# A change to a kernel

A Trainium2 kernel in Tile. Each change is traced through the code before it is run; then its result is given, and at the end why.

## The inputs

From the reference program:

~~~python
D_MODEL = 1024
BATCH = 1
SEQ = 256
DEPTH = 2
GRID_W = 64
CTX_LEN = 256
N_EVEN = (DEPTH + 1) // 2
N_ODD = DEPTH // 2
H_A = 4
DK_A = 128
DV_A = 128
H_B = 4
DK_B = 64
DV_B = 128
CONV_W = 3
CHUNK = 32
MIX_W = H_A * DV_A + H_B * DV_B
N_HEADS_C = 8
N_KV_C = 2
GROUP_C = N_HEADS_C // N_KV_C
HEAD_DIM = 128
AXIS_DIM = HEAD_DIM // 2
Q_BLOCK = 128
ROPE_THETA = 10000.0
D_QKV_C = (N_HEADS_C + 2 * N_KV_C) * HEAD_DIM
D_FF = ((8 * D_MODEL // 3 + 255) // 256) * 256
AB_SPLIT = (H_A * DK_A, H_A * DV_A, H_A * DV_A, H_A * DK_A, H_A * DK_A,
            2 * H_B * DK_B, H_B * DV_B, H_B * DV_B, 4 * H_B)
D_AB_IN = sum(AB_SPLIT)
CHUNK_2 = 64
N_MIXERS = 2
N_CONV_LAYERS = (DEPTH + 1) // 2
N_GDN_LAYERS = DEPTH // 2
CONV_WIDTH = 3
GDN_HEADS = 8
GDN_HEAD_DIM = D_MODEL // GDN_HEADS
GDN_QK_DIM = GDN_HEADS * GDN_HEAD_DIM
GDN_V_DIM = GDN_HEADS * GDN_HEAD_DIM
GDN_CONV_WIDTH = 4
GDN_IN_DIM = 2 * GDN_QK_DIM + 2 * GDN_V_DIM + 2 * GDN_HEADS
N_GROUPS = 8
TOP_K = 2
def setup_inputs(seed=0):
    out = dict(first_inputs(seed))
    for name, value in second_inputs(seed + 1).items():
        if name != "x":
            out[name + "_2"] = value
    return out
def setup_inputs(seed=0):
    import zlib
    import numpy as np
    out = dict(_drawn_inputs(seed))
    spreads = {}
    factors = {'hgrn_lb': 3.114,
     'ab_out_g': 4.707,
     'attn_qk_g': 8.0,
     'gdn_norm_w_2': 32.196,
     'moe_group_b_2': 4.625,
     'moe_expert_b_2': 13.532}
    for name, (base, spread) in spreads.items():
        noise = np.random.default_rng([zlib.crc32(name.encode()), seed]).standard_normal(out[name].shape)
        drawn = base * np.exp(spread * noise) if base else spread * noise
        out[name] = __import__('jax').numpy.asarray(drawn.astype(out[name].dtype))
    for name, factor in factors.items():
        out[name] = (out[name] * factor).astype(out[name].dtype)
    return out
~~~

## The kernel

This version passes the check below. Parts that the changes do not touch are left out, as marked.

~~~python
import math
from contextlib import ExitStack
import numpy as np
import concourse.bass as bass
import concourse.tile as tile
from concourse import mybir
from concourse._compat import with_exitstack
FT = mybir.dt.float32
BF = mybir.dt.bfloat16
FR = mybir.dt.float32r
I32 = mybir.dt.int32
AF = mybir.ActivationFunctionType
OP = mybir.AluOpType
AX = mybir.AxisListType
PSUM = bass.MemoryType.PSUM
D = 1024
KD = 8
DFF = 2816
NCH = DFF // 128
EPS = 1e-6
CTX, LAT = 0, 1
def bc(ap, axis, n):
    a = ap.unsqueeze(axis)
    shape = list(a.shape)
    shape[axis] = n
    return a.to_broadcast(shape)
def rev(ap):
    return ap.rearrange("p (s t) -> p s t", s=2)[:, :, ::-1]
def seq(ap):
    return ap.rearrange("p (s t) -> p s t", s=2)
class Net:
    NR2 = 6
    def __init__(self, ctx, tc, P):
        self.ctx, self.tc, self.nc, self.P = ctx, tc, tc.nc, P
        nc = self.nc
        self.flip = 0
        self.const = ctx.enter_context(tc.tile_pool(name="const", bufs=1))
        self.wk = ctx.enter_context(tc.tile_pool(name="wk", bufs=2))
        self.ps = ctx.enter_context(tc.tile_pool(name="ps", bufs=1, space=PSUM))
        self.ring = None
        self.Xl = self.const.tile([128, 2, 1024], FT, name="Xl")
        self.X = [self.Xl[:, 0, :], self.Xl[:, 1, :]]
        self.set_banks(A=(0, 1, 2, 3), B=(0, 1, 2, 3), Y=(4, 5, 6, 7), F=(4, 5, 6, 7))
        self.setup()
    def pool(self, st, name, bufs=1):
        return st.enter_context(self.tc.tile_pool(name=name, bufs=bufs, reuse_waits="tile"))
    def bank(self, group, shape, dt=FT):
        banks = self.banks[group]
        i = banks.pop(0)
        banks.append(i)
        return self.ps.tile(list(shape), dt, name=f"b{i}", tag=f"b{i}", bufs=1)
    def set_banks(self, **groups):
        self.banks = {k: list(v) for k, v in groups.items()}
    def A(self, shape=(128, 512), dt=FT):
        return self.bank("A", shape, dt)
    def B(self, shape=(128, 512), dt=FT):
        return self.bank("B", shape, dt)
    def Y(self, shape=(128, 512), dt=FT):
        return self.bank("Y", shape, dt)
    def F(self, shape=(128, 512), dt=FT):
        return self.bank("F", shape, dt)
    def slab(self):
        return self.ring.tile([128, self.slab_n], FT, name="slab", tag="slab")
    def open_ring(self, st, n, bufs):
        self.slab_n, self.nring = n, bufs
        self.ring = self.pool(st, "ring", bufs)
    def open_hi(self, st, bufs=3):
        self.whi = self.pool(st, "whi", bufs)
    def wsplit(self, x):
        hl = [self.whi.tile([128, 1024], FR, name=n, tag=n) for n in ("whi", "wlo")]
        return self.split(x, *[t.rearrange("p (a b) -> p a b", a=x.shape[1]) for t in hl])
    def split(self, x, hi, lo):
        self.act(hi, x, AF.Copy)
        self.nc.vector.tensor_tensor(lo, x, hi.bitcast(FT), op=OP.subtract)
        return hi, lo
    def mm3(self, out, l, r, start=True, stop=True):
        self.mm(out, l[0], r[0], start=start, stop=False)
        self.mm(out, l[0], r[1], start=False, stop=False)
        self.mm(out, l[1], r[0], start=False, stop=stop)
    def load_cols(self, view, c0, n):
        m = self.slab_n // 8
        for a in range(c0, c0 + n, m):
            w = self.slab().rearrange("p (k n) -> p k n", k=8)
            e = min(m, c0 + n - a)
            self.dma(w[:, :, :e], view[:, :, a:a + e])
            for b in range(0, e, 256):
                yield w[:, :, b:b + 256]
    def cols256(self, view, c0, n):
        for w in self.load_cols(view, c0, n):
            p = [self.wsplit(w[:, 4 * i:4 * i + 4]) for i in range(2)]
            yield lambda k, p=p: [v[:, k % 4] for v in p[k // 4]]
    def cols128(self, view, c0, n):
        for w in self.load_cols(view, c0, n):
            for i in range(2):
                p = self.wsplit(w[:, :, 128 * i:128 * i + 128])
                yield lambda k, p=p: [v[:, k] for v in p]
    def out_weights(self, view, nch):
        m = self.slab_n // 1024
        for a in range(0, nch, m):
            w = self.slab().rearrange("p (k n) -> p k n", k=m)
# ... lines 101 to 104 left out
    def dma(self, out, in_):
        self.nc.sync.dma_start(out=out, in_=in_)
    def mm(self, out, lhsT, rhs, start=True, stop=True, **kw):
        self.nc.tensor.matmul(out, lhsT, rhs, start=start, stop=stop, skip_group_check=True, **kw)
# ... lines 109 to 111 left out
    def act(self, out, in_, f, **kw):
        self.nc.scalar.activation(out, in_, f, **kw)
    def copy(self, out, in_):
        self.flip ^= 1
        if self.flip:
            self.act(out, in_, AF.Copy)
        else:
            self.nc.vector.tensor_copy(out, in_)
# ... lines 120 to 125 left out
    def tt(self, out, a, b, op, eng=None):
        (eng or self.nc.vector).tensor_tensor(out, a, b, op=op)
    def stt(self, out, in0, s, in1, op0, op1, **kw):
        self.nc.vector.scalar_tensor_tensor(out, in0, s, in1, op0=op0, op1=op1, **kw)
# ... lines 130 to 135 left out
    def setup(self):
        nc, P, c = self.nc, self.P, self.const
# ... lines 138 to 147 left out
        self.ones = c.tile([128, 128], FT, name="ones")
# ... lines 149 to 166 left out
    def silu_cols(self, conds, name):
        nc = self.nc
        cs = self.const.tile([128, 8, 32], FT, name=name)
        nc.vector.memset(cs, 0.0)
        for i, cvec in enumerate(conds):
            t = self.col8(self.wk, cvec, f"cvec{i}")
            s = self.wk.tile([128, 8], FT, name="csig", tag="csig")
            self.act(s, t, AF.Sigmoid)
            nc.vector.tensor_mul(cs[:, :, i], s, t)
        return cs
    def ada_new(self, name, nc_, b):
        t = self.const.tile([128, nc_, 6, 8], FT, name=name)
        bt = self.const.tile([128, 6, 8], FT, name=name + "b")
        self.dma(bt, b.rearrange("(m p k) -> p m k", m=6, k=8))
        return t, bt
# ... lines 182 to 209 stand in the diff
        for kq in range(4):
            self.tr(pt[:, kq, :], row.rearrange("q (p k) -> q k p", k=4)[:, kq, :])
        ptv = pt.rearrange("p k (m g r) -> p m g k r", m=2, g=2)
        for cnd in range(ncond):
            nc.vector.tensor_tensor(
                a[:, cnd, m0:m0 + 2, :].rearrange("p m (g k) -> p m g k", g=2), ptv[:, :, :, :, cnd],
                bt[:, m0:m0 + 2, :].rearrange("p m (g k) -> p m g k", g=2), op=OP.add)
        yield
    def mod_cols(self, pool, adaT, g, which, cnd, name):
        t = pool.tile([128, 8], FT, name=name, tag=name)
        a = adaT[0]
        self.stt(t, a[:, cnd, which + 1, :], 1.0, g, OP.add, OP.mult)
        return t, a[:, cnd, which, :]
    def gate_bc(self, pool, adaT, g, which, cnd, name):
        nc = self.nc
        gc = self.wk.tile([128, 8], FT, name="gcol", tag="gcol")
        nc.vector.tensor_mul(gc, adaT[0][:, cnd, which, :], g)
        out = pool.tile([128, 1024], FT, name=name, tag=name)
        ov = out.rearrange("t (p k) -> t k p", k=8)
        for hf in range(2):
            dg = self.wk.tile([128, 4, 128], FT, name="diag", tag="diag", bufs=1)
            nc.vector.tensor_tensor(dg, bc(self.ident, 1, 4), bc(gc[:, 4 * hf:4 * hf + 4], 2, 128), op=OP.mult)
            p = self.A((128, 4, 128))
            self.mm(p.rearrange("p a b -> p (a b)"), self.ones, dg.rearrange("p a b -> p (a b)"))
            self.copy(ov[:, 4 * hf:4 * hf + 4, :], p)
        return out
    def norm_scale(self, x, xn):
        nc = self.nc
        ssq = self.wk.tile([128, 1], FT, name="ssq", tag="ssq", bufs=4)
        self.act(xn.rearrange("t k p -> t (k p)"), x, AF.Square, accum_out=ssq)
        rs = self.rstd(ssq, D)
        nc.vector.tensor_scalar(xn, x.rearrange("t (p k) -> t k p", k=8), rs[:, 0:1], None, op0=OP.mult)
    def norm_T(self, pool, x, A, B, hT, t0, xn=None, f32=None):
        nc = self.nc
        if xn is None:
            xn = pool.tile([128, 8, 128], FT, name="xn", tag="xn", bufs=2)
        self.norm_scale(x, xn)
        for k4 in range(2):
            p = self.A((128, 4, 128))
            for j in range(4):
                self.tr(p[:, j, :], xn[:, 4 * k4 + j, :])
            ks = slice(4 * k4, 4 * k4 + 4)
            if f32 is None:
                t = pool.tile([128, 4, 128], FT, name="nt", tag="nt", bufs=2)
            else:
                t = f32[:, ks, t0:t0 + 128]
            for j in range(4):
                k = 4 * k4 + j
                self.affine(t[:, j], p[:, j, :], A[:, k:k + 1], B[:, k:k + 1])
            if f32 is None:
                hi, lo = hT[0][:, ks, t0:t0 + 128], hT[1][:, ks, t0:t0 + 128]
                self.act(hi, t, AF.Copy)
                nc.vector.tensor_tensor(lo, t, hi.bitcast(FT), op=OP.subtract)
    def resid(self, X, b, y, gb):
# ... lines 264 to 268 left out
        s = self.wk.tile([128, 1], FT, name="ssum", tag="ssum", bufs=4)
        nc.vector.tensor_add(s, ssq[:, 0:1], ssq[:, 1:2])
        rs = self.rstd(s, D)
        for h in range(2):
            sl = slice(h * 512, (h + 1) * 512)
            self.stt(tmp[:, sl], y[h], rs[:, 0:1], gb[:, sl], OP.mult, OP.mult)
            nc.vector.tensor_add(X[b][:, sl], X[b][:, sl], tmp[:, sl])
    def new_hT(self, pool, T, name):
        return tuple(pool.tile([128, 8, T], FR, name=f"{name}{i}", tag=f"{name}{i}") for i in range(2))
    def proj_tok(self, out, hT, b, w):
        for k in range(KD):
            self.mm3(out, [h[:, k, b * 128:(b + 1) * 128] for h in hT], w(k), start=(k == 0), stop=(k == KD - 1))
# ... lines 281 to 287 stand in the diff
                self.mm3(ys[bi][h], [a[:, ch % 2, bi * 128:(bi + 1) * 128] for a in l],
                         [v[:, h * 512:(h + 1) * 512] for v in w], start=(ch == 0), stop=(ch == nch - 1))
        tail = []
        for ch, w in enumerate(self.out_weights(view, nch)):
            if ch % 2 == 0:
                l = lhs(ch // 2)
            if ch < nch - 2:
                for bi in range(len(blks)):
# ... lines 296 to 371 stand in the diff
        lf, F, on = self.log1p(pg_, e, [64, 512], "fg")
        self.stt(lf, x, 0.0, lf, OP.min, OP.subtract)
        nat = [(pl if i == 1 else pg_).tile([64, 512], FT, name=f"nat{i}") for i in range(3)]
        nc.gpsimd.memset(on, 1.0)
        nc.vector.tensor_tensor_scan(F, on, lf, 0.0, op0=OP.mult, op1=OP.add)
        u = ig
        nc.vector.tensor_sub(u, ig, F)
        M = x
        nc.vector.tensor_tensor_scan(M, on, u, 0.0, op0=OP.mult, op1=OP.max)
        em = e
# ... lines 382 to 393 stand in the diff
        qz = pl.tile([128, 4, 512], FT, name="qz")
        nc.gpsimd.memset(qz, 0.0)
        kT = pl.tile([128, 2, 512], FT, name="kTb")
        for c, wp in enumerate(self.cols128(w_in, 2560, 512)):
            p = self.A((128, 2, 256))
            for t in range(2):
                self.proj_feat(p[:, t], wp, hT, slice(256 * t, 256 * t + 256))
            sg_ = pc.tile([128, 512], FT, name="cvx", tag="cvx", bufs=2)
            y = pc.tile([128, 2, 256], FT, name="cvy", tag="cvy", bufs=2)
            w = lambda j: self.abc[:, j * 4 + c:j * 4 + c + 1]
            self.act(y, p, AF.Copy, scale=w(1))
            self.stt(y[:, :, 1:], p[:, :, :255], w(0), y[:, :, 1:], OP.mult, OP.add)
# ... lines 406 to 411 stand in the diff
                    self.stt(qz[r, 2 * c + hh, :], yf[r], 0.125, sg_[r], OP.mult, OP.mult)
            else:
                nc.vector.tensor_mul(kT[:, c - 2, :], yf, sg_)
        vb = pl.tile([128, 4, 4, 129], FT, name="vb")
        nc.gpsimd.memset(vb[:, :, :, 128:129], 1.0)
        for i, wp in enumerate(self.cols256(w_in, 3072, 512)):
            for b in range(4):
# ... lines 419 to 424 stand in the diff
               [(0, 0, 1), (0, 2, 4), (1, 0, 4), (2, 2, 3), (3, 2, 4)])
        for h in range(4):
            W = [pw.tile([128, 10, 128], FT, name=f"W{d}", tag="W") for d in range(2)]
            at = [{}, {}]
            for d in range(2):
                r = 32 * d + h
                pm = self.B()
                self.mm(pm, self.ident[:64, r:r + 1].to_broadcast([64, 128]), nat[1])
                n = 0
                for s, t0, t1 in use[d]:
                    m = t1 - t0
                    wv = W[d][:, n:n + m, :].rearrange("p a b -> p (a b)")
                    self.act(wv, pm[:, t0 * 128:t1 * 128], AF.Exp, scale=-1.0, bias=ucol[:, s, r:r + 1])
                    for t in range(t0, t1):
                        at[d][s, t] = n + t - t0
                        if t == s:
                            sgn = 1 if d == 0 else -1
                            nc.gpsimd.affine_select(W[d][:, n + t - t0, :], W[d][:, n + t - t0, :],
                                                    pattern=[[sgn, 128]], compare_op=OP.is_ge, fill=0.0,
                                                    base=0, channel_multiplier=-sgn)
# ... lines 445 to 455 left out
            for t in range(4):
                p = self.Y((128, 2, 256))
# ... lines 458 to 462 left out
                den = wk.tile([128, 2], FT, name="den", tag="den", bufs=4)
                self.act(den, p[:, :, 128], AF.Abs)
                nc.vector.tensor_tensor(den, den, ecol[:, t, h:64:32], op=OP.max)
                nc.vector.reciprocal(den, den)
                oo = o[:, t, 4 + h, :]
                nc.vector.tensor_scalar(oo, p[:, 0, 0:128], den[:, 0:1], None, op0=OP.mult)
# ... lines 469 to 486 stand in the diff
        self.set_banks(A=(0, 1), B=(2, 3), K=(4, 5), Y=(6, 7))
        pl = self.pool(st, "hg", 2)
        p1 = self.pool(st, "hg1")
# ... lines 490 to 519 left out
        for hp in range(2):
# ... lines 521 to 552 left out
    def hgrn_core(self, pl, h, d, pz, q, v, vm, am, po, lb, oml, rstf):
        nc = self.nc
        T = lambda nm, n=512: pl.tile([128, n], FT, name=nm, tag=nm)
# ... lines 556 to 558 left out
        lf, kk = T("lf"), T("kk")
        self.act(lf, pz, AF.Sigmoid)
        self.act(kk, pz, AF.Sigmoid, scale=-1.0)
        self.act(lf, lf, AF.Ln, scale=omc, bias=lbc)
        nc.gpsimd.tensor_scalar(kk, kk, omc, None, op0=OP.mult)
# ... lines 564 to 630 left out
        nc, P = self.nc, self.P
        pl = self.pool(st, "abo")
        self.set_banks(A=(0, 1, 2, 3), Y=(4, 5, 6, 7), F=(3,))
# ... lines 634 to 641 left out
        for i, c0 in enumerate((1024, 3584)):
# ... lines 643 to 666 left out
    def mixer_c(self, st, hT, X, gb):
        nc, P = self.nc, self.P
        pl = self.pool(st, "at")
        self.set_banks(A=(0, 1, 2), B=(3, 4, 5), Y=(6, 7))
        wv = P["attn_w_qkv"][0].rearrange("(p k) n -> p k n", k=8)
        cs = pl.tile([128, 2, 2, 64], FT, name="rope")
# ... lines 673 to 675 left out
        self.dma(qg, bass.AP(tensor=g_.tensor, offset=g_.offset, ap=[[0, 128], [128, 2], [1, 128]]))
# ... lines 677 to 732 left out
        for g in range(2):
            for b in range(2):
# ... lines 735 to 749 left out
                po = self.Y((128, 4, 128))
# ... lines 751 to 758 left out
        self.set_banks(A=(0, 1, 2, 3), Y=(4, 5, 6, 7), F=(0, 1, 2, 3))
        self.out_pass(P["attn_w_out"][0].rearrange("(k p) n -> p k n", p=128), 8,
                      lambda i: [t[:, 2 * i:2 * i + 2] for t in oT], (2, 3), X, gb)
    def dump(self, X):
        for b in range(4):
            self.dma(self.P["y"][b * 128:(b + 1) * 128, :], X[b])
    def block1(self):
        nc, P = self.nc, self.P
        stop = P.get("stop")
        with ExitStack() as st:
# ... lines 769 to 773 left out
            self.dma(Xc, P["ctx"][0].rearrange("(b t) d -> t b d", t=128))
            self.dma(self.Xl, P["x"][0].rearrange("(b t) d -> t b d", t=128))
            self.cs1 = self.silu_cols([P["c_ctx"], P["c"][0]], "cs1")
            self.ada1 = [self.ada_new(f"ada1_{l}", 2, P["ada_b"][l]) for l in range(2)]
# ... lines 778 to 792 stand in the diff
                    try:
                        next(fills[0])
                        begun[0] = True
                        n -= 1
# ... lines 797 to 803 stand in the diff
                        A, B = self.mod_cols(self.wk, a, ng[:, l, j], 3 * j // 2, c, f"mA{c}")
                        for i in range(2):
                            self.norm_T(tp, X[2 * c + i], A, B, hT, 256 * (c - base) + 128 * i)
# ... lines 807 to 844 stand in the diff
            s = width - 1 - k
            self.stt(y[:, s:], x[:, :256 - s], cols(k), y[:, s:], OP.mult, OP.add)
    def mixer_conv(self, st, hT, gb):
        nc, P = self.nc, self.P
        pl = self.pool(st, "cv", 2)
# ... lines 850 to 852 left out
        self.set_banks(A=(0, 1, 2, 3), Y=(4, 5, 6, 7))
        wv = P["conv_in_w_2"][0].rearrange("(p k) n -> p k n", k=8)
        mT = p1.tile([128, 8, 256], FT, name="mT")
        for s in range(4):
            ws = [self.cols128(wv, g * 1024 + s * 256, 256) for g in (1, 2, 0)]
            for c in range(2):
                wp = [next(w) for w in ws]
                ch = 2 * s + c
# ... lines 861 to 873 left out
    def out_proj(self, pl, aT, w, gb):
        def lhs(i):
            hl = [pl.tile([128, 2, 256], FR, name=f"a{j}", tag=f"a{j}") for j in range(2)]
            return self.split(aT[:, 2 * i:2 * i + 2, :], *hl)
        self.out_pass(w.rearrange("(k p) n -> p k n", p=128), 8, lhs, (0, 1), self.X, gb)
    def mixer_gdn(self, st, norm, gb):
        nc, P, wk = self.nc, self.P, self.wk
        p1 = self.pool(st, "gd1")
        ph = self.pool(st, "gdh")
        hT = self.new_hT(ph, 256, "hT")
        self.open_ring(st, 4096, 3)
        self.open_hi(st, 2)
        self.set_banks(A=(0, 1, 2, 3), B=(4, 5), Y=(6, 7))
# ... lines 887 to 889 left out
        wv = P["gdn_in_w_2"][0].rearrange("(p k) n -> p k n", k=8)
# ... lines 891 to 893 left out
        for i, nm in enumerate(("gdn_a_log_2", "gdn_dt_bias_2")):
# ... lines 895 to 899 left out
        ws = self.wsplit(wbx)
# ... lines 901 to 914 left out
        sp, _, _ = self.log1p(p1, e, [128, 2, 8], "sp")
# ... lines 916 to 923 left out
        pg = self.A((128, 2, 256))
# ... lines 925 to 990 left out
        pl = self.pool(sj, "gd", 2)
        self.set_banks(A=(0, 1, 2, 3, 4, 5), Y=(6, 7))
# ... lines 993 to 995 left out
        for hg in range(2):
# ... lines 997 to 1061 left out
            for c in range(2):
                col = lambda t, h4: t[:, c * 8 + 4 * hg + h4:c * 8 + 4 * hg + h4 + 1]
                R = vb[:, :, c, :]
# ... lines 1065 to 1080 left out
                po = self.Y((128, 4, 128))
# ... lines 1082 to 1099 left out
        self.set_banks(A=(0, 1, 2, 3), Y=(4, 5, 6, 7))
        self.out_proj(self.pool(st, "gdo", 2), oT, P["gdn_out_w_2"][0], gb)
    def first_max(self, v, n, nm):
        nc, pl = self.nc, self.rt
        m = pl.tile([128, 2], FT, name=nm + "m")
        nc.vector.reduce_max(m, v, axis=AX.X)
        eq = pl.tile([128, 2, n], FT, name=nm + "e")
        nc.vector.tensor_tensor(eq, v, bc(m, 2, n), op=OP.is_equal)
        nc.vector.tensor_tensor(eq, eq, bc(self.desc, 1, 2), op=OP.mult)
        t = pl.tile([128, 2], FT, name=nm + "t")
        nc.vector.reduce_max(t, eq, axis=AX.X)
        oh = pl.tile([128, 2, n], FT, name=nm + "o")
# ... lines 1112 to 1135 stand in the diff
        xn = p1.tile([128, 2, 8, 128], FT, name="xnm")
# ... lines 1137 to 1143 stand in the diff
            for k in range(KD):
                self.mm(pr[:, b, :73], hT[:, k, b * 128:(b + 1) * 128], rw[:, k, :], start=False, stop=(k == KD - 1))
        R = lambda nm, *s: rt.tile([128, *s], FT, name=nm)
        lg = R("lg", 2, 73)
        nc.vector.tensor_copy(lg, pr[:, :, :73])
        oh, gm = self.first_max(lg[:, :, 0:8], 8, "g")
        ge, ps = R("ge", 2, 8), R("psel", 2)
        nc.vector.tensor_tensor(ge, lg[:, :, 0:8], bc(gm, 2, 8), op=OP.subtract)
        self.act(ge, ge, AF.Exp)
        nc.vector.reduce_sum(ps, ge, axis=AX.X)
        nc.vector.reciprocal(ps, ps)
        pe, els = R("pe", 2, 8, 8), R("els", 2, 8)
        nc.vector.tensor_tensor(pe, lg[:, :, 8:72].rearrange("t b (g e) -> t b g e", g=8), bc(oh, 3, 8), op=OP.mult)
# ... lines 1157 to 1213 left out
        ps = self.A((128, 2, 128))
# ... lines 1215 to 1218 left out
        wg = P["moe_w_gate_2"][l].rearrange("e (p k) n -> p e k n", k=8)
# ... lines 1220 to 1222 left out
            def f():
                v = self.slab().rearrange("p (e g k n) -> p e g k n", e=4, g=2, k=2)
                for i, w in enumerate((wg, wu)):
                    self.dma(v[:, :, i].rearrange("p e k n -> p e (k n)"),
                             w[:, 4 * g:4 * g + 4, 2 * s:2 * s + 2, :].rearrange("p e k n -> p e (k n)"))
                return v
            return f
        def dn_loader(g, s):
            def f():
                v = self.slab().rearrange("p (e c n) -> p e c n", e=2, c=2)
                self.dma(v.rearrange("p e c n -> p e (c n)"),
                         wd[:, 4 * g + 2 * s:4 * g + 2 * s + 2].rearrange("p e c n -> p e (c n)"))
                return v
            return f
        def sh_loader(i):
            def f():
                v = self.slab()[:, :3072].rearrange("p (g k n) -> p g k n", g=3, k=8)
                for j, nm in enumerate(("shared_w_gate_2", "shared_w_up_2")):
                    self.dma(v[:, j], P[nm][l].rearrange("(p k) n -> p k n", k=8)[:, :, 128 * i:128 * i + 128])
                self.dma(v[:, 2].rearrange("p a b -> p (a b)"), P["shared_w_down_2"][l][128 * i:128 * i + 128, :])
                return v
# ... lines 1244 to 1335 left out
    def overflow(self, tab, os_, g1, g2, xn, A, B, wg, wu, wd, Yacc):
        nc, tc = self.nc, self.tc
        with ExitStack() as st:
            pl = self.pool(st, "ovf")
            n = nc.values_load(tab[0:1, 0:1], min_val=0, max_val=15)
            with tc.For_i(0, n, 1) as i:
# ... lines 1342 to 1364 left out
                pg = self.A()
# ... lines 1366 to 1381 left out
                for hf in range(2):
                    sl = slice(hf * 512, (hf + 1) * 512)
                    py = self.A()
                    for c in range(2):
                        self.mm(py[:32, :], hdT[:, c, :], d[:, c, sl], start=(c == 0), stop=(c == 1))
                    nc.vector.tensor_copy(ysb[:, sl], py[:32, :])
                    for b in range(2):
                        self.mm(Yacc[b][hf], gT[:, b, :], ysb[:, sl], start=False, stop=False)
                nc.vector.tensor_scalar(os_, os_, -32.0, None, op0=OP.add)
    def prep2(self):
        nc, P = self.nc, self.P
        self.cs2 = self.silu_cols([P["c_2"][0]], "cs2")
        self.ada2 = [self.ada_new(f"ada2_{l}", 1, P["ada_b_2"][l]) for l in range(2)]
        self.ng2 = self.const.tile([128, 2, 4, 8], FT, name="ng2")
        self.dma(self.ng2, P["norm_w_2"].rearrange("l j (p k) -> p l j k", k=8))
# ... lines 1397 to 1403 stand in the diff
        self.ones_b = c.tile([128, 128], BF, name="ones_b")
        nc.vector.memset(self.ones_b, 1.0)
        self.iota0 = c.tile([128, 32], FT, name="iota0")
        nc.gpsimd.iota(self.iota0, pattern=[[1, 32]], base=0, channel_multiplier=0, allow_small_or_imprecise_dtypes=True)
        self.iota1 = c.tile([128, 32], FT, name="iota1")
# ... lines 1409 to 1416 stand in the diff
            stop = P.get("stop")
            for l in range(2):
                a = self.ada2[l]
                def norm(pool, hT):
                    A, B = self.mod_cols(self.wk, a, self.ng2[:, l, 0], 0, 0, "mA1")
                    with ExitStack() as s3:
                        tp = self.pool(s3, "xn")
                        for b in range(2):
                            self.norm_T(tp, self.X[b], A, B, hT, 128 * b)
                with ExitStack() as s2:
                    hp = self.pool(s2, "h5")
                    gb = self.gate_bc(hp, a, self.ng2[:, l, 1], 2, 0, "gb1")
                    if l == 0:
                        hT = self.new_hT(hp, 256, "hT")
                        norm(hp, hT)
                        self.mixer_conv(s2, hT, gb)
                    else:
                        self.mixer_gdn(s2, lambda hT: norm(hp, hT), gb)
                if stop == 5 + 2 * l:
                    return
                with ExitStack() as s2:
                    hp = self.pool(s2, "h6")
                    A, B = self.mod_cols(self.wk, a, self.ng2[:, l, 2], 3, 0, "mA1")
                    gb = self.gate_bc(hp, a, self.ng2[:, l, 3], 5, 0, "gb1")
# ... lines 1441 to 1443 left out
def host_consts():
# ... lines 1445 to 1456 left out
    T, axis = 256, 64
# ... lines 1458 to 1479 left out
    arrays, P = {}, {}
# ... lines 1481 to 1484 left out
        P[name] = nc.dram_tensor(f"in_{name}_dram", a.shape, mybir.dt.from_np(a.dtype), kind="ExternalInput").ap()
# ... lines 1486 to 1490 left out
~~~

## The check

Each version is built for the chip and then run in the instruction-level simulator with its race detector on. The run must end, and the outputs must be finite and agree with the reference within bounds. A version can fail by a data race, a semaphore race, a deadlock, NaN or inf, wrong values, a read of memory that it has not written, or a refusal by the build. The simulator fills memory that was never written with NaN and refuses most reads of bytes that still belong to an earlier tile. Tile gives a tile its slot at its first write; tiles of one tag take their slots in the order in which the code first writes them, while other ready work may be reordered; a deadlock over slots is found when the kernel is built. The race detector takes semaphore waits and drains, with what follows from them, as order. Queue order serves between TensorE's matmuls and transposes, except in the row-tile case below; on another engine it does not order a compute instruction's write after an earlier compute instruction's read, whatever the distance. It also counts as data races, when nothing orders them, two engines on one PSUM bank and 32-partition quadrant, reads included; two matmuls from different row tiles of one tiling mode into one bank and quadrant; and two Pool instructions in which different Q7 cores both read or both write the same 16 partitions, the cores being counted from each operand's start partition. A wait on an engine's compute instruction covers its earlier compute instructions. Most reads of SBUF or PSUM bytes last written under another tensor's name are refused, padding included.

## Change 1, to the kernel above

~~~diff
--- before.py
+++ after.py
@@ -182,28 +182,48 @@
     def ada_pair(self, *a):
         for _ in self.ada_steps(*a):
             pass
+    def open_ada(self, st, bufs):
+        self.aring = self.pool(st, "ada", bufs)
+    def ada_slab(self, w, k, m):
+        s = self.aring.tile([128, 2, 1024], FT, name="aslab", tag="aslab")
+        self.dma(s, w.rearrange("(p k) (m n) -> p k m n", k=8, m=6)[:, k:k + 2, m, :])
+        return s
+    def ada_sums(self, adaT, w, cs, m, ncond):
+        nc = self.nc
+        a, bt = adaT
+        acc = [self.aring.tile([128, 1024], FT, name="acc", tag="acc", bufs=2) for _ in range(ncond)]
+        for k in range(0, 8, 2):
+            s = self.ada_slab(w, k, m)
+            for j in range(2):
+                for i in range(ncond):
+                    c = cs[:, k + j, i:i + 1]
+                    if k + j == 0:
+                        nc.vector.tensor_scalar(acc[i], s[:, j], c, None, op0=OP.mult)
+                    else:
+                        self.stt(acc[i], s[:, j], c, acc[i], OP.mult, OP.add)
+            if k < 6:
+                yield
+        p = self.F((128, 2, 8))
+        for i in range(ncond):
+            for k in range(8):
+                self.mm(p[:, i, k:k + 1], acc[i].rearrange("q (p k) -> q k p", k=8)[:, k, :], self.ones[:, 0:1])
+        nc.vector.tensor_tensor(a[:, :ncond, m, :], p[:, :ncond], bc(bt[:, m, :], 1, ncond), op=OP.add)
+        yield
     def ada_steps(self, adaT, w, cs, m0, ncond):
         nc = self.nc
         a, bt = adaT
         pg = self.F()
-        nk = self.slab_n // 1024
-        wv = w.rearrange("(p h k) n -> p h k n", h=8 // nk, k=nk)
-        for kh in range(8 // nk):
-            sl = []
-            for mi in range(2):
-                s = self.slab()
-                v = s.rearrange("p (k n) -> p k n", k=nk)
-                self.dma(v, wv[:, kh, :, (m0 + mi) * 1024:(m0 + mi + 1) * 1024])
-                sl.append(v)
-            for k in range(nk):
-                kk = kh * nk + k
+        for kh in range(0, 8, 2):
+            sl = [self.ada_slab(w, kh, m0 + mi) for mi in range(2)]
+            for k in range(2):
                 for mi in range(2):
                     for gq in range(2):
                         j = 2 * mi + gq
                         rhs = sl[mi][:, k, :].rearrange("q (p k) -> q p k", k=8)[:, :, gq * 4:gq * 4 + 4]
-                        self.mm(pg[32 * j:32 * j + 32, :], cs[:, kk, :], rhs, start=(kk == 0), stop=(kk == 7),
+                        self.mm(pg[32 * j:32 * j + 32, :], cs[:, kh + k, :], rhs, start=(kh + k == 0), stop=(kh + k == 7),
                                 tile_position=(0, 32 * j))
-            yield
+            if kh < 6:
+                yield
         row = self.wk.tile([128, 512], FT, name="adarow", tag="adarow", bufs=1)
         nc.vector.tensor_copy(row, pg)
         pt = self.F((128, 4, 128))
@@ -281,7 +301,7 @@
     def proj_feat(self, out, w, hT, t=slice(None)):
         for k in range(KD):
             self.mm3(out, w(k), [h[:, k, t] for h in hT], start=(k == 0), stop=(k == KD - 1))
-    def out_pass(self, view, nch, lhs, blks, X, gb):
+    def out_pass(self, view, nch, lhs, blks, X, gb, fill=None):
         ys = [[self.Y(), self.Y()] for _ in blks]
         def mul(bi, ch, l, w):
             for h in range(2):
@@ -296,76 +316,92 @@
                     mul(bi, ch, l, w)
             else:
                 tail.append((ch, l, w))
+            if fill:
+                fill(ch)
         for bi, b in enumerate(blks):
             for t in tail:
                 mul(bi, *t)
             self.resid(X, b, ys[bi], gb)
-    def ffn(self, st, w_in, w_out, hT, halves, X, gbs, fill):
+    def ffn(self, w_in, w_out, norm, halves, X, gates, fill, in_steps, out_steps):
         nc = self.nc
-        pool = self.pool(st, "ffn")
         T = 256 * len(halves)
-        hid = pool.tile([128, NCH, T], FT, name="hid")
-        wv = w_in.rearrange("(p k) (g n) -> p k g n", k=8, g=2)
-        ws = [self.load_cols(wv[:, :, g, :], 0, DFF) for g in range(2)]
-        for s in range(NCH // 2):
-            w2 = [next(w) for w in ws]
-            for c in range(2):
-                w = [self.wsplit(v[:, :, 128 * c:128 * c + 128]) for v in w2]
-                w = [lambda k, p=p: [v[:, k] for v in p] for p in w]
-                pg, pu = self.A(), self.A()
-                for t in range(len(halves)):
-                    tt = slice(256 * t, 256 * t + 256)
-                    self.proj_feat(pg[:, tt], w[0], hT, tt)
-                    self.proj_feat(pu[:, tt], w[1], hT, tt)
-                sg = pool.tile([128, T], FT, name="sg", tag="sg", bufs=2)
-                self.act(sg, pg[:, :T], AF.Silu)
-                nc.vector.tensor_mul(hid[:, 2 * s + c, :], sg, pu[:, :T])
-                fill()
-        fill(0)
-        for t, blks in enumerate(halves):
-            def lhs(i):
-                hl = [pool.tile([128, 2, 256], FR, name=f"hid{j}", tag=f"hid{j}", bufs=2) for j in range(2)]
-                return self.split(hid[:, 2 * i:2 * i + 2, 256 * t:256 * t + 256], *hl)
-            self.out_pass(w_out.rearrange("(c p) n -> p c n", p=128), NCH, lhs, blks, X, gbs[t])
+        def every(steps):
+            def f(i):
+                n = int((i + 1) * steps) - int(i * steps)
+                if n:
+                    fill(n)
+            return f
+        with ExitStack() as st:
+            pool = self.pool(st, "ffn")
+            hid = pool.tile([128, NCH, T], FT, name="hid")
+            self.open_ada(st, 3)
+            wv = w_in.rearrange("(p k) (g n) -> p k g n", k=8, g=2)
+            ws = [self.load_cols(wv[:, :, g, :], 0, DFF) for g in range(2)]
+            with ExitStack() as s2:
+                self.set_banks(A=(0, 1, 2, 3), F=(4, 5, 6, 7))
+                hT = self.new_hT(self.pool(s2, "ffx"), T, "hT")
+                norm(hT)
+                pg = self.pool(s2, "ffg", 2)
+                for s in range(NCH // 2):
+                    w2 = [next(w) for w in ws]
+                    for c in range(2):
+                        w = [self.wsplit(v[:, :, 128 * c:128 * c + 128]) for v in w2]
+                        w = [lambda k, p=p: [v[:, k] for v in p] for p in w]
+                        ps = [self.A() for _ in range(2)]
+                        for t in range(len(halves)):
+                            tt = slice(256 * t, 256 * t + 256)
+                            for i in range(2):
+                                self.proj_feat(ps[i][:, tt], w[i], hT, tt)
+                        sg = pg.tile([128, T], FT, name="sg", tag="sg")
+                        self.act(sg, ps[0][:, :T], AF.Silu)
+                        nc.vector.tensor_mul(hid[:, 2 * s + c, :], sg, ps[1][:, :T])
+                        every(in_steps)(2 * s + c)
+            self.set_banks(A=(0, 1, 2, 3), F=(0, 1, 2, 3), Y=(4, 5, 6, 7))
+            po = self.pool(st, "ffo", 2)
+            gbs = gates(po)
+            for t, blks in enumerate(halves):
+                def lhs(i):
+                    hl = [po.tile([128, 2, 256], FR, name=f"hid{j}", tag=f"hid{j}") for j in range(2)]
+                    return self.split(hid[:, 2 * i:2 * i + 2, 256 * t:256 * t + 256], *hl)
+                self.out_pass(w_out.rearrange("(c p) n -> p c n", p=128), NCH, lhs, blks, X, gbs[t], every(out_steps))
+            fill(0)
     def mixer_ab(self, st, hT, X, gates, fill):
         nc, P = self.nc, self.P
         w_in = P["ab_w_in"][0].rearrange("(p k) n -> p k n", k=8)
         op_ = self.pool(st, "ab_o")
         o = op_.tile([128, 4, 8, 128], FT, name="ab_o")
         with ExitStack() as s2:
-            self.mlstm(s2, w_in, hT, o)
-        fill(10)
+            self.mlstm(s2, w_in, hT, o, fill)
         with ExitStack() as s2:
             self.hgrn(s2, w_in, hT, o)
         pg = self.pool(st, "ab_g")
         self.ab_out(st, w_in, hT, o, X, gates(pg))
-    def mlstm(self, st, w_in, hT, o):
+    def mlstm(self, st, w_in, hT, o, fill):
         nc, P, wk = self.nc, self.P, self.wk
         self.set_banks(A=(0, 1), B=(2, 3, 4), Y=(5, 6), F=(7,))
         pl = self.pool(st, "ml")
         sg = ExitStack()
+        self.open_ada(sg, 2)
         pg_, pc = self.pool(sg, "mlg"), self.pool(sg, "mlc", 2)
         wr = pg_.tile([128, 8, 16], FT, name="wbg")
         self.dma(wr, w_in[:, :, 4096:4112])
-        wg = pg_.tile([128, 8, 128], FT, name="wbgx")
-        nc.gpsimd.memset(wg, 0.0)
-        gb = pg_.tile([1, 128], FT, name="gbrow")
-        nc.vector.memset(gb, 0.0)
+        ws = [pg_.tile([128, 8, 128], FR, name=f"wbg{i}") for i in range(2)]
+        gb = pg_.tile([128, 1], FT, name="gbcol")
+        nc.gpsimd.memset(gb, 0.0)
+        zero = pg_.tile([128, 128], FT, name="zero")
+        nc.gpsimd.memset(zero, 0.0)
+        for t in ws:
+            nc.gpsimd.tensor_copy(t, bc(zero, 1, 8))
         for src, dst in ((0, 0), (2, 32), (1, 64), (3, 96)):
-            nc.gpsimd.tensor_copy(wg[:, :, dst:dst + 4], wr[:, :, 4 * src:4 * src + 4])
-            self.dma(gb[:, dst:dst + 4], P["ab_gate_b"][0, src:src + 1, :])
-        one = pg_.tile([1, 512], FT, name="one_row")
-        nc.vector.memset(one, 1.0)
-        pg = self.A()
-        ws = self.split(wg, *[pg_.tile([128, 8, 128], FR, name=f"wbg{i}") for i in range(2)])
-        self.mm(pg, gb, one, start=True, stop=False)
-        for k in range(KD):
-            self.mm3(pg, [v[:, k, :] for v in ws], [h[:, k, :] for h in hT], start=False, stop=(k == KD - 1))
+            self.split(wr[:, :, 4 * src:4 * src + 4], *[t[:, :, dst:dst + 4] for t in ws])
+            self.dma(gb[dst:dst + 4, :], P["ab_gate_b"][0, src:src + 1, :].rearrange("o h -> h o"))
+        pg = self.B()
+        self.proj_feat(pg, lambda k: [v[:, k] for v in ws], hT)
         ig = pg_.tile([64, 512], FT, name="ig")
         x = pg_.tile([64, 512], FT, name="fgx")
         for dst, r in ((ig, 0), (x, 64)):
-            nc.vector.tensor_copy(dst[0:32, :], pg[r:r + 32, :])
-            nc.vector.tensor_copy(seq(dst[32:64, :]), rev(pg[r + 32:r + 64, :]))
+            nc.vector.tensor_scalar(dst[0:32, :], pg[r:r + 32, :], gb[r:r + 32, :], None, op0=OP.add)
+            nc.vector.tensor_scalar(seq(dst[32:64, :]), rev(pg[r + 32:r + 64, :]), gb[r + 32:r + 64, :], None, op0=OP.add)
         e = pg_.tile([64, 512], FT, name="fge")
         self.act(e, x, AF.Abs)
         self.act(e, e, AF.Exp, scale=-1.0)
@@ -382,12 +418,12 @@
         nc.vector.tensor_add(em, F, M)
         self.act(em, em, AF.Exp, scale=-1.0)
         for i, t in enumerate((u, M, em)):
-            nc.gpsimd.tensor_copy(nat[i][0:32, :], t[0:32, :])
-            nc.gpsimd.tensor_copy(seq(nat[i][32:64, :]), rev(t[32:64, :]))
+            self.copy(nat[i][0:32, :], t[0:32, :])
+            self.copy(seq(nat[i][32:64, :]), rev(t[32:64, :]))
         ucol = pl.tile([128, 4, 64], FT, name="ucol")
         ecol = pl.tile([128, 4, 64], FT, name="ecol")
         for i, dst in ((0, ucol), (2, ecol)):
-            p = self.A((128, 4, 64))
+            p = self.B((128, 4, 64))
             for b in range(4):
                 self.tr(p[:, b, :], nat[i][:, b * 128:(b + 1) * 128])
             nc.vector.tensor_copy(dst, p)
@@ -406,6 +442,7 @@
             self.stt(y[:, :, :255], p[:, :, 1:], w(2), y[:, :, :255], OP.mult, OP.add)
             yf = y.rearrange("p s t -> p (s t)")
             self.act(sg_, yf, AF.Sigmoid)
+            fill(1)
             if c < 2:
                 for hh in range(2):
                     r = slice(64 * hh, 64 * hh + 64)
@@ -419,6 +456,9 @@
                 p = self.A()
                 self.proj_tok(p[:, :256], hT, b, wp)
                 self.copy(vb[:, b, 2 * i:2 * i + 2, 0:128], p[:, :256].rearrange("t (h e) -> t h e", h=2))
+                if b % 2:
+                    fill(1)
+        fill(8)
         sg.close()
         pw = self.pool(st, "mlw", 3)
         use = ([(0, 0, 4), (1, 1, 4), (2, 2, 4), (3, 3, 4)],
@@ -469,18 +509,13 @@
                 self.stt(oo, p[:, 1, 0:128], den[:, 1:2], oo, OP.mult, OP.add)
     def log1p(self, pl, e, shape, nm):
         nc = self.nc
-        y = pl.tile(shape, FT, name=nm + "y")
-        d = pl.tile(shape, FT, name=nm + "d")
-        z = pl.tile(shape, FT, name=nm + "z")
+        y, d, z = (pl.tile(shape, FT, name=nm + c) for c in "ydz")
         nc.vector.tensor_scalar(y, e, 1.0, None, op0=OP.add)
-        nc.vector.tensor_scalar(d, y, 1.0, None, op0=OP.subtract)
+        nc.vector.tensor_scalar(z, e, -0.5, 1.0, op0=OP.mult, op1=OP.add)
+        self.stt(d, y, 1.0, e, OP.subtract, OP.subtract)
         self.act(y, y, AF.Ln)
-        nc.vector.tensor_scalar(z, d, 0.0, None, op0=OP.is_equal)
-        nc.vector.tensor_add(d, d, z)
-        nc.vector.tensor_add(y, y, z)
-        nc.vector.reciprocal(d, d)
-        nc.vector.tensor_mul(y, y, d)
-        nc.vector.tensor_mul(y, y, e)
+        nc.vector.tensor_mul(d, d, z)
+        nc.vector.tensor_sub(y, y, d)
         return y, d, z
     def hgrn(self, st, w_in, hT, o):
         nc = self.nc
@@ -778,15 +813,15 @@
             ng = self.const.tile([128, 2, 4, 8], FT, name="ng1")
             self.dma(ng, P["norm_g"].rearrange("l j (p k) -> p l j k", k=8))
             a0, a1 = self.ada1
-            self.ada_pair(a0, P["ada_w"][0], self.cs1, 0, 2)
+            with ExitStack() as s2:
+                self.open_ada(s2, 6)
+                self.ada_pair(a0, P["ada_w"][0], self.cs1, 0, 2)
             v1 = self.rows_to_cols(
                 [P["hgrn_lb"].rearrange("d j (h p) -> (d j h) p", p=128),
                  P["ab_conv"][0].rearrange("j (c p) -> (j c) p", p=128),
                  P["ab_out_g"][0].rearrange("(h p) -> h p", p=128)], 44, "v1")
             self.hlb, self.abc, self.outg = v1[:, 0:24], v1[:, 24:36], v1[:, 36:44]
             fills = [self.ada_steps(a0, P["ada_w"][0], self.cs1, m, 2) for m in (2, 4)]
-            fills += [self.ada_steps(a1, P["ada_w"][1], self.cs1, m, 2) for m in (0, 2, 4)]
-            fills += self.prep2()
             begun = [False]
             def run_fill(n=1):
                 while fills and (n > 0 or begun[0]):
@@ -797,7 +832,7 @@
                     except StopIteration:
                         fills.pop(0)
                         begun[0] = False
-            def norm(pool, a, l, j, hT, conds, base=0):
+            def norm(a, l, j, hT, conds, base=0):
                 with ExitStack() as s3:
                     tp = self.pool(s3, "xn")
                     for c in conds:
@@ -807,38 +842,33 @@
             with ExitStack() as s2:
                 hp = self.pool(s2, "h1")
                 hT = self.new_hT(hp, 512, "hT")
-                norm(hp, a0, 0, 0, hT, (CTX, LAT))
+                norm(a0, 0, 0, hT, (CTX, LAT))
                 self.mixer_ab(s2, hT, X, lambda pool: [self.gate_bc(pool, a0, ng[:, 0, 1], 2, c, f"gb{c}") for c in (CTX, LAT)],
                               run_fill)
             if stop == 1:
                 return self.dump(X)
-            with ExitStack() as s2:
-                self.set_banks(A=(0, 1, 2, 3), Y=(4, 5, 6, 7), F=(4, 5, 6, 7))
-                hp = self.pool(s2, "h2")
-                hT = self.new_hT(hp, 512, "hT")
-                norm(hp, a0, 0, 2, hT, (CTX, LAT))
-                gbs = [self.gate_bc(hp, a0, ng[:, 0, 3], 5, c, f"gb{c}") for c in (CTX, LAT)]
-                self.ffn(s2, P["ffn_w_in"][0], P["ffn_w_out"][0], hT, ((0, 1), (2, 3)), X, gbs,
-                         run_fill)
+            fills += [self.ada_sums(a1, P["ada_w"][1], cs, m, n) for m, cs, n in
+                      [(m, self.cs1, 2) for m in range(2)] + [(m, self.cs1[:, :, 1:2], 1) for m in range(2, 6)]]
+            fills += self.prep2()
+            self.ffn(P["ffn_w_in"][0], P["ffn_w_out"][0], lambda hT: norm(a0, 0, 2, hT, (CTX, LAT)), ((0, 1), (2, 3)), X,
+                     lambda pool: [self.gate_bc(pool, a0, ng[:, 0, 3], 5, c, f"gb{c}") for c in (CTX, LAT)],
+                     run_fill, 2, 0.35)
             if stop == 2:
                 return self.dump(X)
             with ExitStack() as s2:
                 hp = self.pool(s2, "h3")
                 hT = self.new_hT(hp, 512, "hT")
-                norm(hp, a1, 1, 0, hT, (CTX, LAT))
+                norm(a1, 1, 0, hT, (CTX, LAT))
                 gb = self.gate_bc(hp, a1, ng[:, 1, 1], 2, LAT, "gb1")
                 self.mixer_c(s2, hT, X, gb)
             if stop == 3:
                 return self.dump(X)
-            with ExitStack() as s2:
-                self.set_banks(A=(0, 1, 2, 3), Y=(4, 5, 6, 7), F=(4, 5, 6, 7))
-                hp = self.pool(s2, "h4")
-                hT = self.new_hT(hp, 256, "hT")
-                norm(hp, a1, 1, 2, hT, (LAT,), 1)
-                gb = self.gate_bc(hp, a1, ng[:, 1, 3], 5, LAT, "gb1")
-                self.ffn(s2, P["ffn_w_in"][1], P["ffn_w_out"][1], hT, ((2, 3),), X, [gb],
-                         run_fill)
-                run_fill(100)
+            self.ffn(P["ffn_w_in"][1], P["ffn_w_out"][1], lambda hT: norm(a1, 1, 2, hT, (LAT,), 1), ((2, 3),), X,
+                     lambda pool: [self.gate_bc(pool, a1, ng[:, 1, 3], 5, LAT, "gb1")], run_fill, 0.5, 0.25)
+            if fills:
+                with ExitStack() as s2:
+                    self.open_ada(s2, 3)
+                    run_fill(100)
     def conv_taps(self, y, x, cols, width):
         self.act(y, x, AF.Copy, scale=cols(width - 1))
         for k in range(width - 1):
@@ -1112,24 +1142,19 @@
         nc.vector.tensor_tensor(oh, eq, bc(t, 2, n), op=OP.is_equal)
         return oh, m
     def router_weights(self, l):
-        nc, P = self.nc, self.P
-        w = self.const.tile([128, 8, 73], FT, name=f"rw{l}")
-        t = self.wk.tile([128, 512], FT, name="rwt", tag="adarow", bufs=1).rearrange("p (k n) -> p k n", k=8)
-        t2 = self.wk.tile([128, 8, 9], FT, name="rwu", tag="rwu", bufs=1)
-        self.dma(t, P["moe_expert_w_2"][l].rearrange("(p k) n -> p k n", k=8))
-        self.dma(t2[:, :, 0:8], P["moe_group_w_2"][l].rearrange("(p k) n -> p k n", k=8))
-        self.dma(t2[:, :, 8:9], P["shared_gate_w_2"][l].rearrange("(p k) n -> p k n", k=8))
-        nc.gpsimd.tensor_copy(w[:, :, 8:72], t)
-        nc.gpsimd.tensor_copy(w[:, :, 0:8], t2[:, :, 0:8])
-        nc.gpsimd.tensor_copy(w[:, :, 72:73], t2[:, :, 8:9])
-        b = self.const.tile([1, 73], FT, name=f"rb{l}")
-        nc.vector.memset(b, 0.0)
+        P, pl = self.P, self.rt
+        w = pl.tile([128, 8, 73], FT, name="rw")
+        for nm, a, b in (("moe_group_w_2", 0, 8), ("moe_expert_w_2", 8, 72), ("shared_gate_w_2", 72, 73)):
+            self.dma(w[:, :, a:b], P[nm][l].rearrange("(p k) n -> p k n", k=8))
+        b = pl.tile([1, 73], FT, name="rb")
+        self.nc.vector.memset(b, 0.0)
         self.dma(b[:, 0:8], P["moe_group_b_2"][l:l + 1, :])
         self.dma(b[:, 8:72], P["moe_expert_b_2"][l:l + 1, :])
         return w, b
     def moe(self, st, l, A, B, gb):
         nc, P, tc = self.nc, self.P, self.tc
         self.rt = rt = self.pool(st, "rt")
+        rw, rb = self.router_weights(l)
         p1 = self.pool(st, "mo1")
         pl = self.pool(st, "mo", 2)
         hT = p1.tile([128, 8, 256], FT, name="hTm")
@@ -1137,7 +1162,6 @@
         self.set_banks(A=(0, 1, 2, 3), Y=(4, 5, 6, 7))
         for b in range(2):
             self.norm_T(None, self.X[b], A, B, None, 128 * b, xn=xn[:, b], f32=hT)
-        rw, rb = self.rw[l]
         pr = self.A((128, 2, 256))
         for b in range(2):
             self.mm(pr[:, b, :73], self.ones[0:1, :], rb, start=True, stop=False)
@@ -1397,7 +1421,6 @@
         v = self.rows_to_cols([P["conv_w_2"][0].rearrange("j (c p) -> (j c) p", p=128), P["gdn_norm_w_2"]], 25, "v2")
         self.cw2, self.gnw = v[:, 0:24], v[:, 24:25]
         self.gcw = self.rows_to_cols([P["gdn_conv_w_2"][0].rearrange("j (c p) -> (j c) p", p=128)], 96, "v3")
-        self.rw = [self.router_weights(l) for l in range(2)]
         c = self.const
         self.strict_b = c.tile([128, 128], BF, name="strict_b")
         nc.vector.tensor_copy(self.strict_b, self.cst[:, 4, :])
@@ -1409,8 +1432,7 @@
         nc.vector.tensor_scalar(self.iota1, self.iota0, 1.0, None, op0=OP.add)
         self.desc = c.tile([128, 8], FT, name="desc")
         nc.vector.tensor_scalar(self.desc, self.iota0[:, 0:8], -1.0, 8.0, op0=OP.mult, op1=OP.add)
-        return [self.ada_steps(self.ada2[l], P["ada_w_2"][l], self.cs2, m, 1)
-                for l in range(2) for m in (0, 2, 4)]
+        return [self.ada_sums(self.ada2[l], P["ada_w_2"][l], self.cs2, m, 1) for l in range(2) for m in range(6)]
     def block2(self):
         P = self.P
         with ExitStack() as st:
~~~

### Trace

1. The hunks in order.
 - `ada_slab`, `ada_sums` and `ada_steps`: weight slabs move to a pool "ada" (tag "aslab", 8 KiB per partition each). A VectorE sum goes into "acc" (4 KiB, two slots), and ones-matmuls write an F bank.
 - `out_pass`: an optional `fill`.
 - `ffn`: owns its pools, banks and norm; `fill` calls are spaced by `every`.
 - `mixer_ab` and `mlstm`: fills move inside; gate bias becomes the column "gbcol"; gate weights are split straight into FR tiles; banks move from A to B; the nat copies use `self.copy`.
 - `log1p`: new formula.
 - `block1`: fills are rebuilt, with `ada_sums` for `a1` and block 2.
 - `router_weights` moves to pool "rt". `prep2` returns `ada_sums`.

2. Arithmetic of `ada_sums`. `ada_slab` takes `(p k) (m n)` rows k and k+1 of block m, so s[p, j, n] is w[8p+k+j, 1024m+n]. `cs[:, k + j, i:i + 1]` is a [128, 1] FT pointer scalar for the same row. The first trip (k=0, j=0) writes `acc[i]` by `tensor_scalar`; the other seven rows add in place. The matmul with lhsT `acc` viewed `q k p` and rhs `ones[:, 0:1]` gives out[p] = sum over q of acc[q, 8p+k], landing in `p[:, i, k:k + 1]`. The bias layout `(m p k) -> p m k` matches. Up to sixteen matmuls start in one bank with `start=True`. Does one spoil another? Each is a group of one matmul, and the Trainium skill's PSUM page says a start clears bits over the bank, not data. Nothing accumulates afterwards, so the columns survive.

3. `run_fill`: `while fills and (n > 0 or begun[0])`. With n=1, `next` sets `begun` and n=0, and the loop goes on until `StopIteration`. So a call always finishes the generator it began. With `ada_sums` (yields after k=0, 2, 4 and one final) n=2 goes 1, 0, -1, -2 and then pops. No generator is left half-open holding "acc" slots or an F bank. With two conditions, both "acc" slots are taken and are released by the matmuls before the next generator first writes.

4. mLSTM fills. `fills` holds two `ada_steps`. The call at c=0 runs m0=2 and the call at c=1 runs m0=4; later calls, `fill(8)` among them, find an empty list. So nothing uses `aring` after `sg.close()`. Two "aslab" slots serve one kh trip: two DMAs, eight matmuls, then release. `pg` and `pt` share bank 7 under `F=(7,)`; `row` is copied out before `pt` is first written, so the single slot turns over without a cycle.

5. Gate part of `mlstm`. Both FR tiles are zeroed by Pool from `zero`, then four slices of 4 columns are split by ScalarE and VectorE. Every byte is written before `proj_feat`. `gb` is memset over 128 partitions and overwritten at 0–3, 32–35, 64–67 and 96–99. `tensor_scalar` has one PSUM input and an SBUF pointer scalar on the same partitions as that input: one tensor input from PSUM, which is allowed. Moving the bias from a K=1 matmul to this add leaves the value the same.

6. `log1p`: y = fl(1+e), d = (y-1)-e is the rounding excess, and ln(1+e) ≈ ln(y) - d/(1+e). z = 1 - e/2 is a chord of 1/(1+e) on [0, 1], and d is of rounding size, so the error is negligible. d reads `y` before the in-place Ln, an order Tile's dependency tracking supplies. The returned `F` and `on` are overwritten in `mlstm` before use.

7. First call, `ada_pair` under `open_ada(s2, 6)`: m0=0 with two conditions. With m0=2 and 4 from the fills, `a0` is fully written for both conditions before the first gate.

8. Which parts of `a1` are written? `ada_new` gives a tile [128, 2, 6, 8] and only DMAs the bias tile; it clears nothing. The fills are `[(m, self.cs1, 2) for m in range(2)] + [(m, self.cs1[:, :, 1:2], 1) for m in range(2, 6)]`. For m=0 and 1, ncond=2, so the store `a[:, :ncond, m, :]` covers indices 0 and 1. For m=2, ncond=1: i=0, c = column 1 of cs1, which is the latent condition, since `silu_cols([P["c_ctx"], P["c"][0]])` puts c at i=1. The store is `a[:, :1, 2, :]`, index 0. The same holds through m=5. The latent sums land in the context slot, and `a[:, 1, 2:6, :]` has no writer.

9. Who reads that slot? `CTX, LAT = 0, 1`. After the first FFN, `norm(a1, 1, 0, hT, (CTX, LAT))` reads m=0 and 1, both written. Next comes `self.gate_bc(hp, a1, ng[:, 1, 1], 2, LAT, "gb1")`, whose `nc.vector.tensor_mul(gc, adaT[0][:, cnd, which, :], g)` reads `a[:, 1, 2, :]`. Could something rescue it? `a1` is passed whole to `ada_sums`, not as a slice at index 1. The `ada_steps` generators for `a1` are removed, and the other new generators go to `self.ada2`. The tile sits in "const" under its own name. So the read meets bytes never written, on every schedule. `mod_cols` with which=3, reading m=3 and 4, and the last gate, m=5, would meet the same hole.

10. Do the block 2 sums share it? `ada2_l` has one condition and is read with cnd 0, so index 0 is right there.

11. FFN structure. In the input phase A is banks 0–3 and F 4–7; in the output phase A and F share 0–3 while Y holds 4–7. Each bank has its own one-slot tag, and no F tile outlives its generator. Eighteen generators against 22 fill points of the input phase finish inside the first `ffn`, before `a1` is read, so the fault is not one of lateness. The later `if fills` is skipped.

12. Router: "rw" gets columns 0–8, 8–72 and 72–73, all 73; "rb" is memset, then partly loaded. Both are complete. The SBUF total cannot be formed from the printed lines.

13. Weighing: the build shows no printed cycle or illegal operand, and no unordered pair was found. The certain fault is step 9's read of the latent gate of `a1`, whose values were stored one index too low. NaN would only follow from it, so the forecast is a read of memory never written.

Verdict before the run: it reads memory that it has not written, or goes out of bounds (chance of passing: 3 in 100).

### Result

The version read memory that it had not written, or went out of bounds.

~~~text
RuntimeError: Attempt to read data for sbuf tensor ada1_1_102 (id: 20) accessed memory that's uninitialized
~~~

## Trying a fix

Steps 8 and 9 found it: `ada1_1_102` in the message is the `ada1_1` tile behind `a1`, whose latent slot has no writer for m=2 to 5. A repair must aim those four stores at index 1; block 2 needs no such shift.

~~~diff
--- before.py
+++ after.py
@@ -848,6 +848,6 @@
             if stop == 1:
                 return self.dump(X)
-            fills += [self.ada_sums(a1, P["ada_w"][1], cs, m, n) for m, cs, n in
-                      [(m, self.cs1, 2) for m in range(2)] + [(m, self.cs1[:, :, 1:2], 1) for m in range(2, 6)]]
+            fills += [self.ada_sums(a1, P["ada_w"][1], self.cs1, m, 2) for m in range(2)]
+            fills += [self.ada_sums((a1[0][:, 1:2], a1[1]), P["ada_w"][1], self.cs1[:, :, 1:2], m, 1) for m in range(2, 6)]
             fills += self.prep2()
             self.ffn(P["ffn_w_in"][0], P["ffn_w_out"][0], lambda hT: norm(a0, 0, 2, hT, (CTX, LAT)), ((0, 1), (2, 3)), X,
~~~

The view `a1[0][:, 1:2]` sends each one-condition store to the latent slot, so the readers of m=2 to 5 with `LAT` find written bytes, and no reader asks for the context slot there. Shapes, tile counts and instruction counts stay as they were. The remaining risk is a later fault in block 2 or in the left-out lines, which the stopped run could not show; it is small, since the build already passed. Chance of passing: 90 in 100.

The patched version passed the check.

The pass confirms that the view at index 1 reaches the slot that the `LAT` readers use; no later fault shows in this check, though the patched version was not run on a chip. The patch cures the fault and gives up no overlap and no part of the change. Context entries m=2 to 5 stay unwritten, and no printed line reads them. No other printed place needs mending: block 2 uses condition 0 throughout.

## Why change 1 failed

The deciding rule is the checker's: most reads of bytes that nothing has written are refused, the `tensor_mul` of `gate_bc` among them. Before the change, `ada_steps` ran for `a1` with `ncond` 2 for m0=0, 2 and 4, so both conditions of all six entries were stored.

By the code a chip would be harmed too: the layer's latent gates, and its FFN scale and shift, would come from whatever bytes lay there (not run).

The trace in hindsight. Steps 8 and 9 decided it, and the pass of the patched version bears them out. Recounted: 6 sums for `a1` plus 12 for block 2 make 18 generators, one finished per call over 22 input-phase fills, so the fault is not one of lateness. Four yields per generator and n running to -2 also hold. Step 5 says too much where it calls the value the same: the bias is now added after the fp32 sum instead of before it, so the result agrees only up to rounding. That had no part in the failure. The SBUF total in step 12 was left unformed, and both versions did build. The failing run said nothing of what follows the read; the patched version's run showed no race or wrong value there.

To carry over. When a helper that writes the first n entries of an axis is handed a sliced input to do one entry, check that the store index moves with the slice, and list a writer for every slot that later code reads by its named index.
